# A change to a kernel

A Trainium2 kernel in raw Bass. Each change is traced through the code before it is run; then its result is given, and at the end why.

## The inputs

From the reference program:

~~~python
D_MODEL = 2048
BATCH = 1
SEQ = 256
DEPTH = 2
N_META = 16
HEAD_DIM = 64
SSM_WIDTH = D_MODEL // 2
SSM_GROUP = 16
SSM_GROUPS = SSM_WIDTH // SSM_GROUP
SSM_STATE = 64
FOX_WIDTH = D_MODEL // 4
FOX_HEADS = FOX_WIDTH // HEAD_DIM
DSA_WIDTH = D_MODEL - SSM_WIDTH - FOX_WIDTH
DSA_HEADS = DSA_WIDTH // HEAD_DIM
KV_RANK = D_MODEL // 16
IDX_HEADS = 16
IDX_DIM = 64
TOPK_MAX = 256
ROPE_THETA = 500000.0
ROT_DIM = HEAD_DIM // 4
D_FF = 11 * D_MODEL // 4
CONV_WIDTH = 3
Q_BLOCK = 128
LN_EPS = 1e-5
RMS_EPS = 1e-6
NEG_INF = -1e30
DT_MIN = 0.001
DT_MAX = 0.1
ALPHA = (2.0 * DEPTH) ** 0.25
BETA = (8.0 * DEPTH) ** -0.25
IN_SPLITS = (SSM_WIDTH, FOX_WIDTH, FOX_WIDTH, FOX_WIDTH, FOX_HEADS, DSA_WIDTH, KV_RANK,
             IDX_HEADS * IDX_DIM, IDX_DIM, IDX_HEADS)
IN_WIDTH = sum(IN_SPLITS)
SPLIT_POINTS = tuple(int(s) for s in np.cumsum(IN_SPLITS)[:-1])
GROUP_SPLIT_POINTS = (SSM_WIDTH, SSM_WIDTH + FOX_WIDTH)
kernel_name = 'hybrid_s5_fox_dsa_trunk'
~~~

The reference program's inputs, by name, type and shape:

~~~text
x: float32 [1, 256, 2048]
meta_tokens: float32 [16, 2048]
ln_in_g: float32 [2048]
ln_in_b: float32 [2048]
w_in: float32 [2, 2048, 4312]
ssm_lam_re: float32 [2, 64, 64]
ssm_lam_im: float32 [2, 64, 64]
ssm_log_dt: float32 [2, 64]
ssm_b_re: float32 [2, 64, 64, 16]
ssm_b_im: float32 [2, 64, 64, 16]
ssm_c_re: float32 [2, 64, 16, 64]
ssm_c_im: float32 [2, 64, 16, 64]
ssm_d: float32 [2, 1024]
ssm_glu_w: float32 [2, 1024, 1024]
ssm_glu_b: float32 [2, 1024]
fox_f_bias: float32 [2, 8]
kv_norm_g: float32 [2, 128]
w_kv_up: float32 [2, 128, 1024]
mix_norm_g: float32 [2, 2048]
w_out: float32 [2, 2048, 2048]
ln1_g: float32 [2, 2048]
ln1_b: float32 [2, 2048]
w_up: float32 [2, 2048, 11264]
conv_w: float32 [2, 3, 11264]
conv_b: float32 [2, 11264]
w_down: float32 [2, 5632, 2048]
ln2_g: float32 [2, 2048]
ln2_b: float32 [2, 2048]
~~~

## The kernel

This version passes the check below. Parts that the changes do not touch are left out, as marked.

~~~python
from contextlib import ExitStack
import concourse.bass as bass
import numpy as np
from concourse import mybir
F32 = mybir.dt.float32
F32R = mybir.dt.float32r
ALU = mybir.AluOpType
ACT = mybir.ActivationFunctionType
AX_X = mybir.AxisListType.X
P = 128
D_MODEL, SEQ, N_META, DEPTH = 2048, 256, 16, 2
NT = SEQ + N_META
HEAD = 64
SSM_W, GROUP, STATE = D_MODEL // 2, 16, 64
HEADS = 8
KV_RANK = 128
IDX_HEADS = 16
# ... lines 18 to 20 left out
LN_EPS, RMS_EPS = 1e-5, 1e-6
# ... lines 22 to 24 left out
SCALE = HEAD ** -0.5
TWO_PI_LOW = 6.283185
ROUND = 12582912.0
DT = D_MODEL // P
FT = D_FF // P
UT = SSM_W // P
ST = SSM_W // GROUP * STATE // P
MASK_T = 96
QT = [(s, min(MASK_T, NT - s)) for s in range(0, NT, MASK_T)]
NQ = len(QT)
KB = 4
SLOTS = 4
# ... lines 37 to 42 left out
def first_block(layer, phase):
    names = list(PHASES)
    return layer * BLOCKS_PER_LAYER + sum(PHASES[n][0] * PHASES[n][1] for n in names[:names.index(phase)])
def first_group(layer, phase):
    names = list(PHASES)
    return layer * GROUPS_PER_LAYER + sum(PHASES[n][0] for n in names[:names.index(phase)])
def first_split(layer, phase):
    return layer * SPLIT_PER_LAYER + sum(PHASES[n][0] * PHASES[n][1] for n in SPLIT[:SPLIT.index(phase)])
def first_low(layer, phase):
# ... lines 52 to 68 stand in the diff
LAST_T0 = (N_META - 2, N_META)
UNITS = 2 * HEADS * NQ
S_BANKS = (4, 5, 3)
V_BANKS = (4, 5, 7, 0, 1, 3)
Y_BANKS = (1, 2, 1, 4, 5, 6)
GATE_NORM = 3
FOX_NORM = UNITS // 2 + 3
CONST = {}
_at = 0
for _name, _cols in (("ident", P), ("ones", P), ("perm", P), ("rope_c", NT), ("rope_s", NT), ("time", NT),
                     ("causal", MASK_T), ("sel", 2 * HEADS), ("later", NT // 2)):
# ... lines 80 to 92 left out
def hybrid_trunk(nc, x, stream, consts, params, ssm_b, ssm_c, w_kv, out):
    with ExitStack() as ctx:
# ... lines 95 to 97 left out
        cursor = {"at": base}
        def place(name, shape, dt=F32, at=None):
            size = 4 * int(np.prod(shape[1:]))
            where = cursor["at"] if at is None else at
            t = nc.alloc_sbuf_tensor_at(name, shape, dt, offset=where)
            if at is None:
                cursor["at"] += (size + 31) // 32 * 32
# ... lines 105 to 113 stand in the diff
        rstd, _ = place("rstd", [P, NT])
        low = cursor["at"]
        x_hi, e = place("x_hi", [P, DT, NT], F32R, at=low)
        high = e
# ... lines 118 to 123 left out
        w_lo, e = place("w_lo", [P, SLOTS, KB, 2 * P], F32R, at=e)
        w_lo_end = e
        hsum, _ = place("hsum", [P, 2, NT], at=ffn_end)
        assert e <= nc.sbuf_usable_end, (e, nc.sbuf_usable_end)
        end = nc.sbuf_usable_end
        sq_first, _ = place("sq_first", [P, DT, NT], at=high)
        sq_down, e = place("sq_down", [P, DT, NT], at=w_lo_end)
# ... lines 131 to 137 stand in the diff
        small, e = place("small", [P, 20, ST], at=e)
        ident_r, e = place("ident_r", [P, MASK_T], F32R, at=e)
        causal_r, e = place("causal_r", [P, MASK_T], F32R, at=e)
        sel_r, e = place("sel_r", [P, 2 * HEADS], F32R, at=e)
        mixer_end = e
        sq_out, _ = place("sq_out", [P, DT, NT], at=mixer_end)
        v_tok, e = place("v_tok", [P, 2, NQ, 512], at=mixer_end)
        y_tok, e = place("y_tok", [P, 2, NQ, 512], at=e)
        gate_sq, _ = place("gate_sq", [P, UT, NT], at=e - UT * NT * 4)
# ... lines 147 to 155 left out
        y_at = (end - DT * NT * 4) // 32 * 32
        assert e <= y_at and w_lo_end <= y_at
        y_hi, e = place("y_hi", [P, DT, NT], F32R, at=y_at)
        b_st, e = place("b_st", [P, UT, 2, 4, GROUP], at=mixer_end)
        c_st, e = place("c_st", [P, UT, 2, 4, GROUP], at=e)
# ... lines 161 to 166 stand in the diff
        angle, e = place("angle", [P, ST, PW], at=e)
        mag, e = place("mag", [P, ST, PW], at=e)
        terms, e = place("terms", [P, 2, 8, PW, GROUP], at=e)
        table, e = place("table", [P, 4, 4, NJ], at=e)
# ... lines 171 to 180 stand in the diff
            at, n = CONST[name]
# ... lines 182 to 188 stand in the diff
        def chunk(c):
            return slice(4 * c, 4 * c + 4) if c < PIVOT // 4 else slice(PIVOT + 2 * c - 6, PIVOT + 2 * c - 4)
# ... lines 191 to 199 stand in the diff
        w_loaded = [sem(f"w_loaded{s}") for s in range(SLOTS)]
        block_used = sem("block_used")
        hi_made, in_lo_made, lo_made = sem("hi_made"), sem("in_lo_made"), sem("lo_made")
        psum_free = sem("psum_free")
# ... lines 204 to 214 left out
        p_made, p_read, s_made, y_mm, y_read = (sem(n) for n in ("p_made", "p_read", "s_made", "y_mm", "y_read"))
        gelu_made, sig_made, glu_made, glu_sq, glu_ms, glu_sd, ymul = (sem(n) for n in (
            "gelu_made", "sig_made", "glu_made", "glu_sq", "glu_ms", "glu_sd", "ymul"))
        glu_summed = sem("glu_summed")
        rot_made, roped = sem("rot_made"), sem("roped")
        ckv_sq, ckv_ms, ckv_sd, ckv_normed, kv_mm, kv_made = (sem(n) for n in (
            "ckv_sq", "ckv_ms", "ckv_sd", "ckv_normed", "kv_mm", "kv_made"))
        f_neg, f_exp, f_ln, cum_made = sem("f_neg"), sem("f_exp"), sem("f_ln"), sem("cum_made")
        vt_made, v_made = sem("vt_made"), sem("v_made")
# ... lines 224 to 231 left out
        dve_step = sem("dve_step")
# ... lines 233 to 235 left out
        def _(sp):
            for c in range(4):
                sp.dma_start(h[:, 4 * c:4 * c + 4, :], x[:, 4 * c:4 * c + 4, :]).then_inc(x_loaded[c], 16)
            sp.dma_start(par[:, :], params).then_inc(par_loaded, 16)
# ... lines 240 to 248 stand in the diff
                            src = stream[bass.ds(it * SLOTS + (first + b), 1), :, :].rearrange("a p (k m) -> p (a k) m", k=KB)
                            sp.wait_ge(free, it * SLOTS + (count + b + 1))
                            sp.dma_start(raw[:, b, :, :], src).then_inc(w_loaded[b], 16)
# ... lines 252 to 256 left out
        def _(pool):
            nc.gpsimd.memset(ones[:, :], 1.0).then_inc(ones_made, 1)
            for l in range(DEPTH):
# ... lines 260 to 262 left out
                pool.dma_start(wkv[:, :], w_kv[l]).then_inc(mix_loaded, 16)
                pool.dma_start(b_st[:, :, :, :, :], ssm_b[l]).then_inc(mix_loaded, 16)
                pool.dma_start(c_st[:, :, :, :, :], ssm_c[l]).then_inc(mix_loaded, 16)
                nc.gpsimd.memset(abp[:, :, :, :, :], 0.0).then_inc(zeroed, 1)
                nc.gpsimd.memset(cap[:, :, :, :, :, :], 0.0).then_inc(zeroed, 1)
                nc.gpsimd.memset(kexp[:, :, :, :], 0.0).then_inc(zeroed, 1)
        @block.tensor
        def _(pe):
# ... lines 271 to 287 left out
            def split_block(phase, slot, b, bank, tiles, rhs, ready=None, t0=0):
                lo_w = w_low(phase, slot)
                for kk in range(KB):
                    k = b * KB + kk
                    if ready and k % 2 == 0:
                        pe.wait_ge(*ready(k))
                    hi, lo = (part[:, t0:NT] for part in rhs(k))
                    for j in range(2):
                        acc = ps[:, bank + j, t0:NT]
                        cols = slice(j * P, j * P + P)
                        pe.matmul(acc, lo_w[:, kk, cols], hi, start=k == 0, stop=False)
                        pe.matmul(acc, w_hi[:, slot, kk, cols], lo, start=False, stop=False)
                        mm = pe.matmul(acc, w_hi[:, slot, kk, cols], hi, start=False, stop=k == tiles - 1)
                mm.then_inc(block_used, 1)
# ... lines 302 to 313 left out
            def layer_norm_sums(n):
# ... lines 315 to 318 left out
                mm.then_inc(mean_made, 1)
                pe.wait_ge(sq_summed, n + 1)
                for k in range(4):
# ... lines 322 to 324 left out
                    mm = pe.matmul(ps[:, 6, 0:NT], ones[:, :], tile, start=k == 0, stop=k == 3)
                mm.then_inc(var_made, 1)
            def decay_transposes(l, m):
                pe.wait_ge(abp_made, l * UT + m + 1)
                if l * UT + m:
                    pe.wait_ge(p_read, l * UT + m)
                for i in range(2 * CH):
                    mm = pe.transpose(ps[:, 4 + i // 4, i % 4 * P:i % 4 * P + P],
                                      abp[:, i // 2, i % 2, :, :].rearrange("p e q -> p (e q)"), const("ident"))
# ... lines 334 to 348 stand in the diff
                            rows = slice(32 * e, 32 * e + 32)
                            mm = pe.matmul(ps[:, 4 + e, c * NJ:c * NJ + NJ], abt[rows, s, c, :],
                                           proj[rows, U0 + m, s * NJ:s * NJ + NJ], start=s == 0, stop=s == CH - 1)
                mm.then_inc(p_made, 1)
            def chunk_outputs(l, m):
# ... lines 354 to 396 stand in the diff
                qs, qn = QT[q]
                ke = qs + qn
# ... lines 399 to 402 left out
                if kind == 0:
# ... lines 404 to 407 left out
                    mm = pe.matmul(s[:, qs:ke], ident_r[0:qn, 0:qn], causal_r[0:qn, 0:qn],
# ... lines 409 to 412 left out
                mm.then_inc(score_made, 1)
# ... lines 414 to 435 left out
            def transpose_values(l):
                for n in range(2 * NQ):
                    ks, kn = QT[n % NQ]
                    if n == NQ:
                        pe.wait_ge(roped, ROPES * (l + 1))
# ... lines 441 to 443 left out
                    mm.then_inc(vt_made, 1)
            def index_scores(l, n):
                j, q = n // NQ, n % NQ
                qs, qn = QT[q]
# ... lines 448 to 450 left out
                pe.matmul(ps[0:qn, 4 + n % 4, 0:qs + qn], proj[b, IQ0 + j // 2, qs:qs + qn],
                          proj[b, IK, 0:qs + qn], start=True, stop=True).then_inc(idx_mm, 1)
            def gate_group(l, g):
                pe.wait_ge(psum_free, first_group(l, "glu") + g + 1)
                for b in range(2):
                    n = 2 * g + b
                    pe.wait_ge(w_loaded[n % SLOTS], ((first_block(l, "glu") + n) // SLOTS + 1) * 16)
                    for kk in range(KB):
# ... lines 459 to 465 stand in the diff
                qs, qn = QT[q]
                pe.wait_ge(ynorm, 6 * l + n + 1)
                if n == 2:
                    pe.wait_ge(yt_made, 6 * l + 1)
                for t in range(4):
                    mm = pe.transpose(ps[:, Y_BANKS[n], t * MASK_T:t * MASK_T + qn],
                                      y_tok[0:qn, kind, q, t * P:t * P + P], const("ident", qn, qn))
                mm.then_inc(yt_mm, 1)
            pe.wait_ge(ones_made, 1)
            first_norm_sums()
            for l in range(DEPTH):
                ln = 2 * l + 1
                in_blocks(l, 0, range(4))
                pe.wait_ge(mix_loaded, 64 * (l + 1))
# ... lines 480 to 486 stand in the diff
                            in_blocks(l, step + 1, (0, 1))
                        if 1 <= m <= UT:
# ... lines 489 to 496 left out
                    else:
# ... lines 498 to 505 left out
                        if more:
                            in_blocks(l, step + 1, (2,))
# ... lines 508 to 514 stand in the diff
                transpose_values(l)
                pe.wait_ge(iw_made, l + 1)
                for g in range(4):
                    for n in range(12 * g, 12 * g + 12):
                        if n in (0, 1, 3):
                            pe.wait_ge(v_made, 6 * l + (1, 2, 2, 3)[n])
                        index_scores(l, n)
                    if g == 0:
                        pe.wait_ge(v_made, 6 * (l + 1))
                        pe.wait_ge(gelu_made, l + 1)
                    gate_group(l, g)
                pe.wait_ge(idx_relu, 48 * (l + 1))
                pe.wait_ge(cum_made, l + 1)
                pe.wait_ge(psum_free, first_group(l, "glu") + 4 + 2)
                for n in range(UNITS + 3):
# ... lines 530 to 537 left out
                    if n == GATE_NORM:
# ... lines 539 to 541 left out
                        mm.then_inc(glu_ms, 1)
# ... lines 543 to 555 left out
        def _(act):
# ... lines 557 to 563 left out
            def layer_norm(n, gain, shift):
# ... lines 565 to 574 left out
                for c in range(CHUNKS):
                    act.wait_ge(scaled, CHUNKS * n + c + 1)
                    for k in range(2 * c, 2 * c + 2):
                        last = act.activation(h[:, k, :], h[:, k, :], ACT.Identity, bias=param(shift[0], shift[1] + k),
                                              scale=param(gain[0], gain[1] + k))
                    last.then_inc(h_made, 1)
                    if n < 2 * DEPTH:
                        act.wait_ge(h_made, CHUNKS * n + c + 1)
                        act.activation(x_hi[:, 2 * c:2 * c + 2, :], h[:, 2 * c:2 * c + 2, :], ACT.Copy).then_inc(xhi_made, 1)
            def pivot_square(n, c):
                t = chunk(c)
                act.wait_ge(centered, norm_base(n) + c + 1)
                act.activation(squares_of(n)[:, t, :], h[:, t, :], ACT.Square).then_inc(squared, 1)
# ... lines 588 to 591 left out
            for l in range(DEPTH):
                ln = 2 * l + 1
# ... lines 594 to 613 stand in the diff
                    act.wait_ge(turns_made, n + 1)
# ... lines 615 to 622 left out
                    act.activation(table[:, 0, :, :], turns[:, 1, :, :], ACT.Sin, bias=HALF_PI, scale=-TWO_PI_LOW).then_inc(table_made, 1)
                def read_transposes(m):
                    act.wait_ge(abt_mm, l * UT + m + 1)
                    act.activation(abt[:, :, :, :].rearrange("p s c q -> p (s c q)").rearrange("p (b t) -> p b t", b=2), ps[:, 4:6, :],
                                   ACT.Copy).then_inc(abt_made, 1)
                def read_kernel(m):
# ... lines 629 to 639 stand in the diff
                cast(l, "in", 6)
                cast(l, "in", 7)
                for step in range(STEPS):
# ... lines 643 to 652 stand in the diff
                        act.wait_ge(f_exp, l + 1)
                        act.activation(fgate[:, 1, :], fgate[:, 1, :], ACT.Ln, bias=1.0).then_inc(f_ln, 1)
                    kvs = KV_STEPS.get(step, ())
                    for i in range(4):
# ... lines 657 to 675 stand in the diff
                    act.wait_ge(vt_made, 6 * l + n + 1)
                    act.activation(v_tok[0:kn, n // NQ, n % NQ, :], ps[0:kn, V_BANKS[n], :], ACT.Copy).then_inc(v_made, 1)
                def gate_out(g):
# ... lines 679 to 690 stand in the diff
                        act.wait_ge(idx_mm, l * 48 + n + 1)
                        if n >= 4:
                            act.wait_ge(idx_used, l * 48 + n - 3)
                        act.activation(relu[0:qn, n % 4, 0:qs + qn], ps[0:qn, 4 + n % 4, 0:qs + qn], ACT.Relu,
                                       scale=SCALE).then_inc(idx_relu, 1)
                    gate_out(g)
                gate_out(4)
                def output_squares(kind, q):
                    n = 6 * l + NQ * kind + q
                    qn = QT[q][1]
                    act.wait_ge(o_read, l * UNITS + (kind + 1) * UNITS // 2 - (NQ - 1 - q))
                    if n:
                        act.wait_ge(ysq, n)
                    act.activation(relu[0:qn, 0:2, 0:256], y_tok[0:qn, kind, q, :].rearrange("p (a b) -> p a b", a=2), ACT.Square,
                                   accum_out=stat[0:qn, 3, NQ * kind + q:NQ * kind + q + 1]).then_inc(ysq, 1)
                def output_deviations(kind):
                    act.wait_ge(ysq, 6 * l + NQ * (kind + 1))
                    for q in range(NQ):
                        n = NQ * kind + q
                        qn = QT[q][1]
                        act.activation(stat[0:qn, 4, n:n + 1], stat[0:qn, 3, n:n + 1], ACT.Sqrt, bias=RMS_EPS,
                                       scale=1.0 / 512).then_inc(ysd, 1)
                def high_part(c):
                    if c < 2:
# ... lines 715 to 721 stand in the diff
                        qs, qn = QT[n % NQ]
# ... lines 723 to 725 left out
                        act.activation(probs[0:qn, n % 3, 0:qs + qn], ps[0:qn, S_BANKS[n % 3], 0:qs + qn], ACT.Exp,
                                       bias=stat[0:qn, 0, n % 4:n % 4 + 1], scale=SCALE,
                                       accum_out=stat[0:qn, 1, n % 4:n % 4 + 1]).then_inc(prob_made, 1)
                    if n >= 3:
                        m = n - 3
                        kind, hd, q = m // (HEADS * NQ), m // NQ % HEADS, m % NQ
# ... lines 732 to 734 left out
                        act.activation(y_tok[0:qn, kind, q, hd * HEAD:(hd + 1) * HEAD], ps[0:qn, 7, 0:HEAD], ACT.Copy,
                                       scale=stat[0:qn, 2, m % 4:m % 4 + 1]).then_inc(o_read, 1)
                    if n == GATE_NORM + 2:
                        act.wait_ge(glu_ms, l + 1)
                        act.activation(rstd[:, :], ps[:, 0, 0:NT], ACT.Sqrt, bias=RMS_EPS, scale=1.0 / SSM_W).then_inc(glu_sd, 1)
# ... lines 740 to 799 left out
        def _(dve):
            steps = {"n": 0}
            def mark(ins):
                steps["n"] += 1
                ins.then_inc(dve_step, 1)
                return steps["n"]
# ... lines 806 to 951 left out
            def output_powers(l, m):
# ... lines 953 to 956 left out
                for half in range(2):
                    rows = slice(64 * half, 64 * half + 64)
                    last = dve.tensor_tensor(
                        cap[rows, m % 2, :, :, :, GROUP * half:GROUP * half + GROUP].rearrange("p c e k q -> p (c e) k q"),
                        terms[rows, 0, :, :, :], terms[rows, 1, :, :, :], ALU.add)
                last.then_inc(cap_made, 1)
            def kernel_skip(l, m):
                n = l * UT + m
# ... lines 965 to 971 stand in the diff
                dve.wait_ge(p_made, n + 1)
                dve.wait_ge(table_made, n + 1)
                dve.tensor_tensor(t1, sums, tripled(table[:, 0, :, :], 2, 2), ALU.mult)
# ... lines 975 to 984 stand in the diff
                mark(dve.tensor_tensor(t2[:, :, ::-1, :], z, table[:, 1:3, :, :].rearrange("p k e j -> p e k j"), ALU.mult))
            def make_states(l, m):
# ... lines 987 to 990 left out
                dve.tensor_tensor(states[:, :, :, :], t1, t2, ALU.add).then_inc(s_made, 1)
            dve.memset(rstd[:, :], 0.0).then_inc(psum_free, 2)
            dve.wait_ge(par_loaded, 16)
            layer_norm(0, (0, "in"))
            for l in range(DEPTH):
# ... lines 996 to 1004 left out
                mark(dve.tensor_scalar(sm[9], sm[8], ROUND, ROUND, ALU.add, ALU.subtract))
                after()
                mark(dve.tensor_tensor(sm[3], sm[8], sm[9], ALU.subtract))
# ... lines 1008 to 1015 stand in the diff
                mark(dve.tensor_scalar(flat[1], angle[:, :, :], ROUND, ROUND, ALU.add, ALU.subtract))
                after()
                mark(dve.tensor_tensor(angle[:, :, :], angle[:, :, :], flat[1], ALU.subtract))
# ... lines 1019 to 1047 left out
                after()
                mark(dve.tensor_tensor(sm[15], sm[15], sm[13], ALU.mult))
# ... lines 1050 to 1057 stand in the diff
                mark(dve.tensor_tensor(tmp[1], c_im, zi, ALU.mult))
                mark(dve.tensor_tensor(tmp[2], c_re, zi, ALU.mult))
                mark(dve.tensor_tensor(tmp[3], c_im, zr, ALU.mult))
# ... lines 1061 to 1067 left out
                def rope(r):
                    dve.wait_ge(rot_made, l * ROPES + r + 1)
# ... lines 1070 to 1072 left out
                    dve.tensor_tensor(rope_tile(r), rope_tile(r), side[:, 0, :], ALU.add).then_inc(roped, 1)
# ... lines 1074 to 1145 left out
                for q, (qs, qn) in enumerate(QT):
                    last = dve.tensor_scalar(iw_tok[0:qn, q, 0:24], ps[0:qn, 6, 32 * q:32 * q + 24], IDX_HEADS ** -0.5, None,
                                             ALU.mult)
                last.then_inc(iw_made, 1)
# ... lines 1150 to 1157 stand in the diff
                    acc = work[0:qn, 0, q, 0:qs + qn]
                    src, wt = relu[0:qn, n % 4, 0:qs + qn], iw_tok[0:qn, q, 8 + j:9 + j]
                    dve.wait_ge(idx_relu, l * 48 + n + 1)
                    if j == 0:
                        dve.tensor_scalar(acc, src, wt, None, ALU.mult).then_inc(idx_used, 1)
                    else:
                        dve.wait_ge(idx_used, l * 48 + n - 2)
                        dve.scalar_tensor_tensor(out=acc, in0=src, scalar=wt, in1=acc, op0=ALU.mult,
                                                 op1=ALU.add).then_inc(idx_used, 1)
# ... lines 1167 to 1181 left out
                def sparse_bias():
# ... lines 1183 to 1186 left out
                    for q, (qs, qn) in enumerate(QT):
# ... lines 1188 to 1190 left out
                        last = dve.scalar_tensor_tensor(out=dsa_bias[0:qn, q, qs:qs + qn], in0=work[0:qn, 1, q, qs:qs + qn],
                                                        scalar=-NEG, in1=const("causal", qn, qn), op0=ALU.mult, op1=ALU.add)
                    last.then_inc(bias_made, 1)
# ... lines 1194 to 1201 left out
                def output_read(kind, q):
                    n = kind * NQ + q
# ... lines 1204 to 1216 stand in the diff
                    if n < UNITS:
                        qs, qn = QT[n % NQ]
# ... lines 1219 to 1234 left out
                    if n == 1:
                        dve.wait_ge(glu_sq, 4 * (l + 1))
                        mark(dve.tensor_tensor(gate_sq[:, 4:8, :], gate_sq[:, 4:8, :], gate_sq[:, 0:4, :], ALU.add))
                        after()
                        dve.tensor_tensor(gate_sq[:, 6:8, :], gate_sq[:, 6:8, :], gate_sq[:, 4:6, :], ALU.add).then_inc(glu_summed, 1)
# ... lines 1240 to 1243 left out
                    if n == GATE_NORM + 3:
                        dve.wait_ge(glu_sd, l + 1)
                        mark(dve.reciprocal(rstd[:, :], rstd[:, :]))
# ... lines 1247 to 1253 stand in the diff
                    if n in (GATE_NORM + 13, GATE_NORM + 17):
                        low_y((n - GATE_NORM - 13) // 4)
# ... lines 1256 to 1332 left out
def blocks_of(w):
    k, m = w.shape
    return w.reshape(k // (KB * P), KB, P, m // (2 * P), 2 * P).transpose(3, 0, 2, 1, 4).reshape(-1, P, KB * 2 * P)
# ... lines 1336 to 1338 left out
        at, n = CONST[name]
# ... lines 1340 to 1342 left out
    rot = HEAD // 4
# ... lines 1344 to 1364 left out
def lay_out(i):
    z = np.zeros
    x = feature_major(np.concatenate([i["meta_tokens"], i["x"][0]], 0))
    stream = []
    for l in range(DEPTH):
        w = i["w_in"][l]
# ... lines 1371 to 1377 stand in the diff
        stream.append(blocks_of(i["w_down"][l]))
    params = z((P, PARAM_COLS), np.float32)
# ... lines 1380 to 1412 left out
~~~

## The check

Each version is built for the chip and then run in the instruction-level simulator with its race detector on. The run must end, and the outputs must be finite and agree with the reference within bounds. A version can fail by a data race, a semaphore race, a deadlock, NaN or inf, wrong values, a read of memory that it has not written, or a refusal by the build. The simulator fills memory that was never written with NaN and refuses most reads of bytes that still belong to an earlier tile. The race detector takes semaphore waits and drains, with what follows from them, as order. Queue order serves between TensorE's matmuls and transposes, except in the row-tile case below; on another engine it does not order a compute instruction's write after an earlier compute instruction's read, whatever the distance. It also counts as data races, when nothing orders them, two engines on one PSUM bank and 32-partition quadrant, reads included; two matmuls from different row tiles of one tiling mode into one bank and quadrant; and two Pool instructions in which different Q7 cores both read or both write the same 16 partitions, the cores being counted from each operand's start partition. A wait on an engine's compute instruction covers its earlier compute instructions. Most reads of SBUF or PSUM bytes last written under another tensor's name are refused, padding included.

## Change 1, to the kernel above

~~~diff
--- before.py
+++ after.py
@@ -52,17 +52,17 @@
     mine = ("in",) if phase == "in" else ("out", "up", "down")
     size = {p: PHASES[p][0] * PHASES[p][1] for p in mine}
     return layer * sum(size.values()) + sum(size[p] for p in mine[:mine.index(phase)])
-U0, IQ0, CKV, FFIW, DQ0, FK0, FV0, FQ0, IK, PADT = 0, 8, 16, 17, 18, 22, 26, 30, 34, 35
+U0, CKV, FFIW, IQ0, DQ0, FK0, FV0, FQ0, IK, PADT = 0, 8, 9, 10, 18, 22, 26, 30, 34, 35
 CH = 4
 NJ = NT // CH
 PW = CH + 1
 GROUPS_IN = PHASES["in"][0]
 STEPS = GROUPS_IN + 1
-ROPE_STEPS = {4: (0, 1), 5: (2, 3), 6: (4, 5), 7: (6, 7), 9: (8,), 10: (9, 10), 11: (11, 12), 16: (13, 14), 17: (15, 16)}
+ROPE_STEPS = {5: (0,), 6: (1, 2), 7: (3, 4), 8: (5, 6), 9: (7, 8), 10: (9, 10), 11: (11, 12), 16: (13, 14), 17: (15, 16)}
 ROPES = 17
-MS_STEP = 8
+MS_STEP = 5
 KV_STEPS = {12: (0, 1), 13: (2, 3), 14: (4, 5), 15: (6, 7)}
-GATE_STEP = 10
+GATE_STEP = 8
 IN_BLOCKS = PHASES["in"][0] * PHASES["in"][1]
 CHUNKS = DT // 2
 PIVOT = 3 * DT // 4
@@ -105,9 +105,7 @@
             return t, where + (size + 31) // 32 * 32
         h, _ = place("h", [P, DT, NT])
         x_lo, _ = place("x_lo", [P, DT, NT], F32R, at=base)
-        raw_at = cursor["at"]
         raw, _ = place("raw", [P, SLOTS, KB, 2 * P])
-        in_lo, _ = place("in_lo", [P, SLOTS, KB, 2 * P], F32R, at=raw_at)
         w_hi, _ = place("w_hi", [P, SLOTS, KB, 2 * P], F32R)
         par, _ = place("par", [P, PARAM_COLS])
         ones, _ = place("ones_p", [P, P])
@@ -131,7 +129,8 @@
         assert e <= end, (e, end)
         proj, e = place("proj", [P, 36, NT], at=high)
         kv, e = place("kv", [P, 8, NT], at=e)
-        y_lo = [place("gated_lo", [P, UT, NT], F32R, at=high)[0], place("attended_lo", [P, UT, NT], F32R, at=e)[0]]
+        y_lo = [place("gated_lo", [P, UT, NT], F32R, at=e)[0], place("attended_lo", [P, UT, NT], F32R, at=high)[0]]
+        in_lo = [place("in_lo_a", [P, SLOTS // 2, KB, 2 * P], F32R, at=e)[0]]
         yssm, e = place("yssm", [P, UT, NT], at=e)
         wkv, e = place("wkv", [P, 1024], at=e)
         cst, e = place("cst", [P, CONST_COLS], at=e)
@@ -161,6 +160,8 @@
         abp, e = place("abp", [P, CH, 2, 4, 2 * GROUP], at=e)
         cap, e = place("cap", [P, 2, 2, 4, PW, 2 * GROUP], at=e)
         kexp, e = place("kexp", [P, CH, 4, 2 * GROUP], at=e)
+        more_lo, e = place("in_lo_b", [P, SLOTS // 2, KB, 2 * P], F32R, at=e)
+        in_lo.append(more_lo)
         abt, e = place("abt", [P, CH, 2, P], at=e)
         a_re, e = place("a_re", [P, UT, 2, 4, PW], at=e)
         a_im, e = place("a_im", [P, UT, 2, 4, PW], at=e)
@@ -171,10 +172,10 @@
         turns, e = place("turns", [P, 2, 4, NJ], at=e)
         decay, e = place("decay", [P, 4, 2 * NJ], at=e)
         states, e = place("states", [P, 4, 2, NJ], at=e)
-        rot, e = place("rot", [P, 4, 4, 2, NJ], at=e)
-        side, e = place("side", [P, 2, NT], at=max(e, y_at + UT * NT * 4))
+        rot, e = place("rot", [P, 3, 4, 2, NJ], at=e)
+        side, e = place("side", [P, 2, NT], at=e)
         fgate, e = place("fgate", [8, 2, NT], at=e)
-        cum, e = place("cum", [P, NT], F32R, at=e)
+        cum, e = place("cum", [P, NT], F32R, at=max(e, y_at + UT * NT * 4))
         assert y_at + UT * NT * 4 <= e - NT * 4 and e <= end, (e, end)
         ps = ctx.enter_context(nc.psum_tensor("ps", [P, 8, 512], F32))
         def const(name, rows=P, cols=None):
@@ -182,7 +183,7 @@
             return cst[0:rows, at:at + (cols or n)]
         def rope_tile(r):
             if r < 9:
-                return proj[:, IQ0 + r if r < 8 else IK, :]
+                return proj[:, IQ0 + r - 1 if r else IK, :]
             return proj[:, DQ0 + r - 9, :] if r < 13 else kv[:, r - 13, :]
         def squares_of(n):
             return (sq_down if n % 2 == 0 else sq_out) if n else sq_first
@@ -191,9 +192,9 @@
         def norm_base(n):
             return 5 * n - 1 if n else 0
         def w_low(phase, slot):
-            return (in_lo if phase == "in" else w_lo)[:, slot, :, :]
+            return in_lo[slot // 2][:, slot % 2, :, :] if phase == "in" else w_lo[:, slot, :, :]
         def rope_bank(r):
-            return 0 if r == ROPES - 1 else 3
+            return 2 if r == ROPES - 1 else 7
         def param(name, at, n=1, rows=P):
             o = PARAM[name][0] + at
             return par[0:rows, o:o + n]
@@ -240,9 +241,10 @@
             for b in range(SLOTS):
                 sp.dma_start(raw[:, b, :, :], stream[b].rearrange("p (k m) -> p k m", k=KB)).then_inc(w_loaded[b], 16)
             for l in range(DEPTH):
-                mixer, ffn = first_block(l, "in") + SLOTS, first_block(l, "out") + SLOTS
+                mixer, gates, ffn = (first_block(l, p) + SLOTS for p in ("in", "glu", "out"))
                 end_at = min(first_block(l + 1, "in") + SLOTS, DEPTH * BLOCKS_PER_LAYER)
-                for first, last, free, count in ((mixer, ffn, block_used, mixer - SLOTS),
+                for first, last, free, count in ((mixer, gates, in_lo_made, first_low(l, "in")),
+                                                 (gates, ffn, block_used, gates - SLOTS),
                                                  (ffn, end_at, lo_made, first_low(l, "out"))):
                     with sp.Fori(0, (last - first) // SLOTS) as it:
                         for b in range(SLOTS):
@@ -334,15 +336,25 @@
                 mm.then_inc(abt_mm, 1)
             def chunk_kernel(l, m):
                 pe.wait_ge(cap_made, l * UT + m + 1)
-                if m:
-                    pe.wait_ge(y_read, l * UT + m)
+                pe.wait_ge(p_read, l * UT + m + 1)
                 for c in range(2):
                     for e in range(4):
-                        mm = pe.matmul(ps[32 * e:32 * e + 32, 2, 0:P], abp[:, CH - 1, c, e, :],
+                        mm = pe.matmul(ps[32 * e:32 * e + 32, 6, 0:P], abp[:, CH - 1, c, e, :],
                                        cap[:, m % 2, c, e, 0:CH, :].rearrange("p k q -> p (k q)"), start=c == 0, stop=c == 1)
                 mm.then_inc(k_mm, 1)
             def chunk_sums(l, m):
                 pe.wait_ge(abt_made, l * UT + m + 1)
+                if m:
+                    pe.wait_ge(y_read, l * UT + m)
+                step = 2 * m + 1
+                made = [r for s in range(step) for r in ROPE_STEPS.get(s, ())] + list(ROPE_STEPS.get(step, ()))[0:1]
+                if made:
+                    pe.wait_ge(roped, l * ROPES + max(made) + 1)
+                if step > MS_STEP:
+                    pe.wait_ge(ckv_sd, l + 1)
+                done = [t for s in range(step) for t in KV_STEPS.get(s, ())] + list(KV_STEPS.get(step, ()))[0:1]
+                if done:
+                    pe.wait_ge(kv_made, l * 8 + max(done) + 1)
                 for c in range(2):
                     for s in range(CH):
                         for e in range(4):
@@ -354,43 +366,48 @@
                 pe.wait_ge(skip_made, l * UT + m + 1)
                 pe.wait_ge(s_made, l * UT + m + 1)
                 for k in range(CH):
-                    pe.matmul(ps[:, 2, k * NJ:NT], kexp[:, k, :, :].rearrange("p e q -> p (e q)"),
+                    pe.matmul(ps[:, 6, k * NJ:NT], kexp[:, k, :, :].rearrange("p e q -> p (e q)"),
                               proj[:, U0 + m, 0:(CH - k) * NJ], start=k == 0, stop=False)
                 for r in range(CH):
                     for c in range(2):
                         for e in range(4):
-                            mm = pe.matmul(ps[32 * e:32 * e + 32, 2, r * NJ + 1:r * NJ + NJ], cap[:, m % 2, c, e, r + 1, :],
+                            mm = pe.matmul(ps[32 * e:32 * e + 32, 6, r * NJ + 1:r * NJ + NJ], cap[:, m % 2, c, e, r + 1, :],
                                            states[:, e, c, 0:NJ - 1], start=False, stop=r == CH - 1 and c == 1)
                 mm.then_inc(y_mm, 1)
             def in_blocks(l, g, blocks):
                 if blocks[0] == 0:
-                    pe.wait_ge(psum_free, first_group(l, "in") + g + 2)
+                    pe.wait_ge(psum_free, first_group(l, "in") + g + 1)
                 for b in blocks:
                     pe.wait_ge(in_lo_made, first_low(l, "in") + 4 * g + b + 1)
-                    split_block("in", (first_block(l, "in") + 4 * g + b) % SLOTS, b, 0, DT, x_parts,
+                    split_block("in", (first_block(l, "in") + 4 * g + b) % SLOTS, b, 2 * (g % 2), DT, x_parts,
                                 (lambda k: (xlo_made, CHUNKS * 2 * l + k // 2 + 1)) if g == 0 else None)
             def side_products(l, step, half):
                 ropes, kvs = ROPE_STEPS.get(step, ()), KV_STEPS.get(step, ())
                 if half < len(ropes):
                     r = ropes[half]
-                    if r == 8:
+                    if r == 1:
                         pe.wait_ge(ckv_sd, l + 1)
                     elif r == 13:
                         pe.wait_ge(kv_made, 8 * (l + 1))
+                    if step % 2 and half and step // 2 < UT:
+                        pe.wait_ge(p_read, l * UT + step // 2 + 1)
                     if l * ROPES + r and r < ROPES - 1:
                         pe.wait_ge(roped, l * ROPES + r)
                     pe.matmul(ps[:, rope_bank(r), 0:NT], const("perm"), rope_tile(r), start=True, stop=True).then_inc(rot_made, 1)
                 if step == MS_STEP and half == 1:
-                    pe.wait_ge(roped, l * ROPES + 8)
+                    pe.wait_ge(p_read, l * UT + step // 2 + 1)
+                    pe.wait_ge(roped, l * ROPES + 1)
                     pe.wait_ge(ckv_sq, l + 1)
-                    pe.matmul(ps[:, 3, 0:NT], ones[:, :], side[:, 1, :], start=True, stop=True).then_inc(ckv_ms, 1)
+                    pe.matmul(ps[:, 7, 0:NT], ones[:, :], side[:, 1, :], start=True, stop=True).then_inc(ckv_ms, 1)
                 if half < len(kvs):
                     t = kvs[half]
                     pe.wait_ge(roped, l * ROPES + 13)
                     pe.wait_ge(ckv_normed, l + 1)
+                    if step % 2 and half:
+                        pe.wait_ge(p_read, l * UT + step // 2 + 1)
                     if l * 8 + t:
                         pe.wait_ge(kv_made, l * 8 + t)
-                    pe.matmul(ps[:, 3, 0:NT], wkv[:, t * P:(t + 1) * P], proj[:, PADT, :],
+                    pe.matmul(ps[:, 7, 0:NT], wkv[:, t * P:(t + 1) * P], proj[:, PADT, :],
                               start=True, stop=True).then_inc(kv_mm, 1)
             def scores(l, n):
                 kind, hd, q = n // (HEADS * NQ), n // NQ % HEADS, n % NQ
@@ -459,7 +476,7 @@
                         for j in range(2):
                             k = b * KB + kk
                             mm = pe.matmul(ps[:, 2 * (g % 2) + j, 0:NT], raw[:, n % SLOTS, kk, j * P:j * P + P],
-                                           yssm[:, k, :], start=k == 0, stop=k == 7)
+                                           proj[:, U0 + k, :], start=k == 0, stop=k == 7)
                     mm.then_inc(block_used, 1)
             def output_transposes(l, kind, q):
                 n = kind * NQ + q
@@ -480,7 +497,7 @@
                 for step in range(STEPS):
                     more = step + 1 < GROUPS_IN
                     m = step // 2
-                    pe.wait_ge(psum_free, first_group(l, "in") + min(step, GROUPS_IN - 1) + 1 + 2)
+                    pe.wait_ge(psum_free, first_group(l, "in") + max(step - 1, 0) + 1 + 2)
                     side_products(l, step, 0)
                     if step % 2 == 0:
                         if more:
@@ -508,7 +525,7 @@
                         side_products(l, step, 1)
                         if more:
                             in_blocks(l, step + 1, (3,))
-                pe.wait_ge(p_read, UT * (l + 1))
+                pe.wait_ge(y_read, UT * (l + 1))
                 for q, (qs, qn) in enumerate(QT):
                     mm = pe.transpose(ps[0:qn, 6, 32 * q:32 * q + 24], proj[0:24, FFIW, qs:qs + qn], const("ident", 24, 24))
                 mm.then_inc(iwt_made, 1)
@@ -594,20 +611,21 @@
                 act.activation(small[:, 0, :], param("log_dt", l * ST, ST), ACT.Exp).then_inc(dt_made, 1)
                 cast(l, "in", 4)
                 act.wait_ge(freq_made, l + 1)
-                flat = [rot[:, c, :, :, :].rearrange("p a b t -> p (a b t)")[:, 0:ST * PW].rearrange("p (s k) -> p s k", k=PW)
-                        for c in range(4)]
+                flat = [t.rearrange("p a b t -> p (a b t)")[:, 0:ST * PW].rearrange("p (s k) -> p s k", k=PW)
+                        for t in (rot[:, 0, :, :, :], rot[:, 1, :, :, :], rot[:, 2, :, :, :], states[:, :, :, :])]
                 act.activation(mag[:, :, :], flat[0], ACT.Exp).then_inc(trig_made, 1)
                 act.activation(flat[2], angle[:, :, :], ACT.Sin, scale=TWO_PI_LOW).then_inc(trig_made, 1)
                 act.activation(flat[3], flat[1], ACT.Sin, bias=HALF_PI, scale=-TWO_PI_LOW).then_inc(trig_made, 1)
                 def read_group(g):
                     act.wait_ge(block_used, first_block(l, "in") + 4 * (g + 1))
-                    dst, src = proj[:, 2 * g:2 * g + 2, :], ps[:, 0:2, 0:NT]
+                    bank = 2 * (g % 2)
+                    dst, src = proj[:, 2 * g:2 * g + 2, :], ps[:, bank:bank + 2, 0:NT]
                     if g < UT // 2:
                         dst = dst.rearrange("p m (r j) -> p m r j", r=CH)
                         src = src.rearrange("p m (j r) -> p m r j", r=CH)
                     if 2 * g == CKV:
                         for half in range(2):
-                            act.activation(proj[64 * half:64 * half + 64, IK, :], ps[64:P, 1, 0:NT], ACT.Copy)
+                            act.activation(proj[64 * half:64 * half + 64, IK, :], ps[64:P, bank + 1, 0:NT], ACT.Copy)
                     act.activation(dst, src, ACT.Copy).then_inc(psum_free, 1)
                 def wave_table(m):
                     n = l * UT + m
@@ -629,11 +647,11 @@
                     act.wait_ge(k_mm, l * UT + m + 1)
                     for e in range(4):
                         rows = slice(32 * e, 32 * e + 32)
-                        last = act.activation(kexp[rows, :, e, :], ps[rows, 2, 0:P].rearrange("p (k q) -> p k q", k=CH), ACT.Copy)
+                        last = act.activation(kexp[rows, :, e, :], ps[rows, 6, 0:P].rearrange("p (k q) -> p k q", k=CH), ACT.Copy)
                     last.then_inc(kexp_made, 1)
                 def read_outputs(m):
                     act.wait_ge(y_mm, l * UT + m + 1)
-                    act.activation(yssm[:, m, :].rearrange("p (j r) -> p r j", r=CH), ps[:, 2, 0:NT].rearrange("p (r j) -> p r j", r=CH),
+                    act.activation(proj[:, U0 + m, :].rearrange("p (j r) -> p r j", r=CH), ps[:, 6, 0:NT].rearrange("p (r j) -> p r j", r=CH),
                                    ACT.Copy).then_inc(y_read, 1)
                 cast(l, "in", 5)
                 read_group(0)
@@ -643,10 +661,10 @@
                     m = step // 2
                     if step == STEPS - 1:
                         act.wait_ge(y_read, UT * (l + 1))
-                        act.activation(yssm[:, :, :], yssm[:, :, :], ACT.Gelu_apprx_tanh).then_inc(gelu_made, 1)
-                    if step == MS_STEP:
+                        act.activation(proj[:, 0:UT, :], proj[:, 0:UT, :], ACT.Gelu_apprx_tanh).then_inc(gelu_made, 1)
+                    if step == MS_STEP + 1:
                         act.wait_ge(ckv_ms, l + 1)
-                        act.activation(rstd[:, :], ps[:, 3, 0:NT], ACT.Sqrt, bias=RMS_EPS, scale=1.0 / KV_RANK).then_inc(ckv_sd, 1)
+                        act.activation(rstd[:, :], ps[:, 7, 0:NT], ACT.Sqrt, bias=RMS_EPS, scale=1.0 / KV_RANK).then_inc(ckv_sd, 1)
                     if step == GATE_STEP:
                         act.wait_ge(f_neg, l + 1)
                         act.activation(fgate[:, 1, :], fgate[:, 1, :], ACT.Exp).then_inc(f_exp, 1)
@@ -657,19 +675,19 @@
                         if i % 2 == 0 and kvs:
                             t = kvs[i // 2]
                             act.wait_ge(kv_mm, l * 8 + t + 1)
-                            act.activation(kv[:, t, :], ps[:, 3, 0:NT], ACT.Copy).then_inc(kv_made, 1)
-                        if i == 1 and step % 2 == 0 and 1 <= m <= UT:
+                            act.activation(kv[:, t, :], ps[:, 7, 0:NT], ACT.Copy).then_inc(kv_made, 1)
+                        if i == 2 and step % 2 == 0 and 1 <= m <= UT:
                             read_outputs(m - 1)
-                        if i == 1 and step % 2 == 1 and m < UT:
+                        if i == 3 and step % 2 == 1 and m < UT:
                             read_kernel(m)
                         if step + 1 < GROUPS_IN:
-                            if i == 2:
+                            if i == 3:
                                 read_group(step + 1)
                             if step + 2 < GROUPS_IN:
                                 cast(l, "in", 4 * (step + 2) + i)
                         if i == 1 and step % 2 == 0 and m < UT:
                             wave_table(m)
-                        if i == 2 and step % 2 == 0 and m < UT:
+                        if i == 3 and step % 2 == 0 and m < UT:
                             read_transposes(m)
                 for n in range(6):
                     kn = QT[n % NQ][1]
@@ -679,12 +697,12 @@
                     if g < 4:
                         act.wait_ge(block_used, first_block(l, "glu") + 2 * (g + 1))
                         for j in range(2):
-                            sg = act.activation(proj[:, 2 * g + j, :], ps[:, 2 * (g % 2) + j, 0:NT], ACT.Sigmoid,
+                            sg = act.activation(yssm[:, 2 * g + j, :], ps[:, 2 * (g % 2) + j, 0:NT], ACT.Sigmoid,
                                                 bias=param("glu_b", l * UT + 2 * g + j))
                         sg.then_inc(psum_free, 1)
                     if g:
                         act.wait_ge(glu_made, 4 * l + g)
-                        act.activation(gate_sq[:, 2 * g - 2:2 * g, :], proj[:, 2 * g - 2:2 * g, :], ACT.Square).then_inc(glu_sq, 1)
+                        act.activation(gate_sq[:, 2 * g - 2:2 * g, :], yssm[:, 2 * g - 2:2 * g, :], ACT.Square).then_inc(glu_sq, 1)
                 for g in range(4):
                     for n in range(12 * g, 12 * g + 12):
                         qs, qn = QT[n % NQ]
@@ -715,7 +733,7 @@
                         act.wait_ge(ymul, 2 * l + c + 1)
                     else:
                         act.wait_ge(yt_made, 6 * l + NQ * (c - 1))
-                    src = proj[:, 4 * c:4 * c + 4, :] if c < 2 else yssm[:, 4 * c - 8:4 * c - 4, :]
+                    src = yssm[:, 4 * c:4 * c + 4, :] if c < 2 else proj[:, 4 * c - 8:4 * c - 4, :]
                     act.activation(y_hi[:, 4 * c:4 * c + 4, :], src, ACT.Copy).then_inc(yhi_made, 1)
                 for n in range(UNITS + 3):
                     if n < UNITS:
@@ -965,7 +983,8 @@
                 dve.wait_ge(kexp_made, n + 1)
                 dve.scalar_tensor_tensor(out=kexp[:, 0, :, :], in0=const("ident").rearrange("p (e q) -> p e q", e=4),
                                          scalar=param("d_skip", n), in1=kexp[:, 0, :, :], op0=ALU.mult, op1=ALU.add).then_inc(skip_made, 1)
-            t1, t2, w, z = (rot[:, c, :, :, :] for c in range(4))
+            t1, t2, z = (rot[:, c, :, :, :] for c in range(3))
+            spare = [t1, t2, z, states[:, :, :, :]]
             def turn_sums(l, m):
                 n = l * UT + m
                 sums = ps[:, 4:8, 0:2 * NJ].rearrange("p e (c j) -> p e c j", c=2)
@@ -975,10 +994,10 @@
                 dve.tensor_tensor(t2[:, :, ::-1, :], sums, table[:, 2:4, :, :].rearrange("p k e j -> p e k j"), ALU.mult).then_inc(p_read, 1)
             def scan_sums(l, m):
                 dve.wait_ge(p_read, l * UT + m + 1)
-                mark(dve.tensor_tensor(w, t1, t2, ALU.add))
+                mark(dve.tensor_tensor(t1, t1, t2, ALU.add))
                 after()
                 mark(dve.tensor_tensor_scan(z.rearrange("p e c j -> p (e c j)"), decay[:, :, :].rearrange("p e j -> p (e j)"),
-                                            w.rearrange("p e c j -> p (e c j)"), 0.0, ALU.mult, ALU.add))
+                                            t1.rearrange("p e c j -> p (e c j)"), 0.0, ALU.mult, ALU.add))
             def turn_back():
                 after()
                 dve.tensor_tensor(t1, z, tripled(table[:, 0, :, :], 2, 2), ALU.mult)
@@ -1008,8 +1027,7 @@
                 dve.wait_ge(mix_loaded, 64 * (l + 1))
                 after()
                 powers = spread(const("time")[:, NT // 2:NT // 2 + PW], ST)
-                flat = [rot[:, c, :, :, :].rearrange("p a b t -> p (a b t)")[:, 0:ST * PW].rearrange("p (s k) -> p s k", k=PW)
-                        for c in range(4)]
+                flat = [t.rearrange("p a b t -> p (a b t)")[:, 0:ST * PW].rearrange("p (s k) -> p s k", k=PW) for t in spare]
                 mark(dve.tensor_tensor(angle[:, :, :], tripled(sm[3], PW, 2), powers, ALU.mult))
                 mark(dve.tensor_tensor(flat[0], tripled(sm[1], PW, 2), powers, ALU.mult))
                 after()
@@ -1050,8 +1068,7 @@
                 mark(dve.tensor_tensor(sm[17], sm[17], sm[13], ALU.mult))
                 low_part(l, "in", SLOTS + 1)
                 after()
-                tmp = [rot[:, c, :, :, :].rearrange("p a b t -> p (a b t)")[:, 0:ST * GROUP].rearrange("p (u e q) -> p u e q", u=UT, e=4)
-                       for c in range(4)]
+                tmp = [t.rearrange("p a b t -> p (a b t)")[:, 0:ST * GROUP].rearrange("p (u e q) -> p u e q", u=UT, e=4) for t in spare]
                 zr, zi = (tripled(s4[c], GROUP, 3) for c in (15, 17))
                 c_re, c_im = c_st[:, :, 0, :, :], c_st[:, :, 1, :, :]
                 mark(dve.tensor_tensor(tmp[0], c_re, zr, ALU.mult))
@@ -1150,8 +1167,8 @@
                 dve.wait_ge(iw_made, l + 1)
                 def gate_apply(g):
                     dve.wait_ge(psum_free, first_group(l, "glu") + g + 3)
-                    y2 = proj[:, 2 * g:2 * g + 2, :]
-                    dve.tensor_tensor(y2, y2, yssm[:, 2 * g:2 * g + 2, :], ALU.mult).then_inc(glu_made, 1)
+                    y2 = yssm[:, 2 * g:2 * g + 2, :]
+                    dve.tensor_tensor(y2, y2, proj[:, U0 + 2 * g:U0 + 2 * g + 2, :], ALU.mult).then_inc(glu_made, 1)
                 for n in range(IDX_HEADS * NQ):
                     j, q = n // NQ, n % NQ
                     qs, qn = QT[q]
@@ -1204,13 +1221,13 @@
                     qs, qn = QT[q]
                     dve.wait_ge(yt_mm, 6 * l + n + 1)
                     for t in range(4):
-                        last = dve.tensor_scalar(yssm[:, 4 * kind + t, qs:qs + qn], ps[:, Y_BANKS[n], t * MASK_T:t * MASK_T + qn],
+                        last = dve.tensor_scalar(proj[:, 4 * kind + t, qs:qs + qn], ps[:, Y_BANKS[n], t * MASK_T:t * MASK_T + qn],
                                                  param("mix_g", l * DT + UT + 4 * kind + t), None, ALU.mult)
                         if t == 3:
                             last.then_inc(yt_made, 1)
                 def low_y(c):
                     dve.wait_ge(yhi_made, 4 * l + c + 1)
-                    src = proj[:, 4 * c:4 * c + 4, :] if c < 2 else yssm[:, 4 * c - 8:4 * c - 4, :]
+                    src = yssm[:, 4 * c:4 * c + 4, :] if c < 2 else proj[:, 4 * c - 8:4 * c - 4, :]
                     dve.tensor_tensor(y_lo[c // 2][:, 4 * (c % 2):4 * (c % 2) + 4, :], src, y_hi[:, 4 * c:4 * c + 4, :].bitcast(F32),
                                       ALU.subtract).then_inc(ylo_made, 1)
                 for n in range(UNITS + 2):
@@ -1247,7 +1264,7 @@
                         after()
                     if GATE_NORM + 4 <= n < GATE_NORM + 12:
                         k = n - GATE_NORM - 4
-                        last = dve.scalar_tensor_tensor(out=proj[:, k, :], in0=proj[:, k, :], scalar=param("mix_g", l * DT + k),
+                        last = dve.scalar_tensor_tensor(out=yssm[:, k, :], in0=yssm[:, k, :], scalar=param("mix_g", l * DT + k),
                                                         in1=rstd[:, :], op0=ALU.mult, op1=ALU.mult)
                         if k % 4 == 3:
                             last.then_inc(ymul, 1)
@@ -1371,7 +1388,7 @@
         at = np.cumsum([0, 1024, 512, 512, 512, 8, 512, 128, 1024, 64, 16])
         u, fq, fk, fv, ff, dq, ckv, iq, ik, iw = (w[:, at[n]:at[n + 1]] for n in range(10))
         pad = z((D_MODEL, 64 - 24), np.float32)
-        stream.append(blocks_of(np.concatenate([u, iq, ckv, ff, iw, pad, ik, dq, fk, fv, fq], 1)))
+        stream.append(blocks_of(np.concatenate([u, ckv, ff, iw, pad, ik, iq, dq, fk, fv, fq], 1)))
         stream.append(blocks_of(i["ssm_glu_w"][l]))
         stream.append(blocks_of(i["w_out"][l]))
         stream.append(blocks_of(i["w_up"][l].reshape(D_MODEL, 2, FT, P).transpose(0, 2, 1, 3).reshape(D_MODEL, -1)))
~~~

### Trace

1. The diff, in order.
- Tile indices: CKV 8, FFIW 9, IQ0 10 to 17. ROPE_STEPS, MS_STEP (5) and GATE_STEP (8) move.
- `in_lo` leaves the bytes of `raw`; it becomes `in_lo_a` over `yssm` and `in_lo_b` after `kexp`. `gated_lo` lies over `yssm`, `attended_lo` over `proj`.
- `rot` goes from 4 parts to 3, with `states` as the spare. `side` and `cum` move.
- `rope_bank` goes from 0/3 to 2/7.
- The stream DMA for "in" is now freed by `in_lo_made`.
- PE: kernel and outputs go from bank 2 to bank 6, `in_blocks` alternates banks 0/1 and 2/3, side products go to bank 7, and new waits on `p_read`, `y_read`, `roped`, `ckv_sd`, `kv_made` appear.
- PE: the wait before the `iwt` transposes becomes `y_read`.
- ACT: `read_group` follows the bank, reads move to other values of `i`, outputs land in `proj[U0+m]`, sigmoid goes to `yssm`.
- DVE: the scan now reads its input from `t1`, and `proj`/`yssm` swap in gate, `output_read` and `low_y`.
- Host: columns reordered to u, ckv, ff, iw, pad, ik, iq and so on.

2. Host order against indices. u fills tiles 0 to 7 and ckv tile 8. ff+iw+pad+ik is 8+16+40+64 = 128 columns, tile 9. iq fills 10 to 17, dq 18 to 21, fk 22, fv 26, fq 30. `2 * g == CKV` holds at g=4, where bank+1 carries tile 9 and rows 64:P are ik. The indices agree.

3. Does group double buffering hold? `psum_free` starts at 2, so it is 3+g after group g is read. `in_blocks` waits for `first_group + g + 1`, which means groups up to g-2 are read. Group 2 (banks 0,1) waits for 3, so group 0 is read. Group 16 waits for 17, so group 14 is read. Closed by that wait. The top of a step waits for `max(step - 1, 0) + 3`, groups up to step-1.

4. Are rope sources read out in time? Step 5, r=0 is IK, group 4, waited for. Step 6, r=1,2 are tiles 10,11, group 5. Step 9, r=7,8 are tiles 16,17, group 8. Step 11, r=12 is tile 21, group 10. All are covered by the wait in step 3.

5. Bank 6. `chunk_kernel` waits `p_read` m+1, so DVE has read the sums of chunk m from banks 4 to 7. ACT reads the kernel; `chunk_outputs` waits `skip_made`, which follows `kexp_made`. `chunk_sums(m)` waits `y_read` m, so output m-1 is read. At the end `pe.wait_ge(y_read, UT * (l + 1))` guards the `iwt` transposes. Closed, provided the PE issues `chunk_sums(m)` ahead of `chunk_kernel(m)`; the odd-step lines that call them are left out.

6. Bank 7 inside the steps. `chunk_sums` at step 7 waits for `roped` of steps before 7 and the first rope of step 7: r up to 3, hence `roped` 4. For half 1 of an odd step the side product waits `p_read`. The ms matmul at step 5 waits `p_read` 3 and `roped` 1; ACT reads it at step 6, and r=1 waits `ckv_sd`. At step 13, kv t=3 (half 1) waits `p_read` 7 and `kv_made` 3. r=13 waits `kv_made` 8. Within the steps bank 7 is handed on correctly.

7. Who uses bank 7 after the last step? The last two side products are in step 17: `17: (15, 16)`. r=15 is half 0; it waits `roped` 15 and writes `ps[:, 7, 0:NT]`. DVE's `rope(15)` waits `rot_made` 16 and ends with `.then_inc(roped, 1)`, making `roped` 16. r=16 is half 1, in bank 2; `if l * ROPES + r and r < ROPES - 1` is false for it, so it does not wait for rope 15. Its clause `step // 2 < UT` is 8 < 8, also false.

8. After that PE waits `y_read` 8. ACT raises that count in `read_outputs(7)`, at step 16, after `y_mm` from step 16. It says nothing of rope 15. Then the `iwt` transposes go to bank 6, and `transpose_values(l)` runs with `V_BANKS = (4, 5, 7, 0, 1, 3)`: n=0 in bank 4, n=1 in bank 5, n=2 in bank 7. The only printed rope wait there is `if n == NQ: pe.wait_ge(roped, ROPES * (l + 1))`, at n=3, one transfer too late.

9. Does the old arrangement show why n=3 sufficed? Rope 15 used bank 3 and rope 16 bank 0. V_BANKS visits 0 at n=3 and 3 at n=5, both after the wait. With `rope_bank` now 7, the visit at n=2 precedes it, and V_BANKS is unchanged.

10. Can another wait order them? On PE between r=15 and n=2, the only printed wait is `y_read`; step 17's group wait stands before r=15. `psum_free` is already at its value from group 16, raised by ACT alone. With STEPS-1 = 17 and GROUPS_IN = 17, `more` is false, so `in_blocks` adds none; m=8 gives no chunk work of its own in the printed guards. ACT's `vt_made` waits run the other way. Lines 441 to 443 inside `transpose_values` are left out; they have to carry the transposes into `ps`, whose `mm` is counted by `vt_made`, and nothing printed shows a `roped` wait there.

11. Is the overlap real? Transpose n=2 has kn = 272-192 = 80 partitions, quadrants 0 to 2, of bank 7. Rope 15 covers all 128 partitions, and its product has to be read by VectorE. The Trainium skill's PSUM page says that TensorE writing a bank and quadrant while VectorE reads it is a collision, and that guarding goes by bank and quadrant rather than address. PE queue order covers the r=15 matmul against the transpose, but not DVE's read. Finding: an unordered PE write against a DVE read in bank 7.

12. Bank 2, rope 16: group 15 (banks 2,3) is read by the step 17 wait, and the next user, `gate_group(1)`, comes after `roped` 17 at n=3. Closed.

13. Aliases. `gated_lo` has the size of `yssm` (8704 bytes), and `low_y` writes each element over its own source; the ACT read is before `yhi_made`. The same holds for `attended_lo` over `proj[0:8]`. `in_lo_a` takes 2*4*256*4 = 8192 bytes, inside `yssm`, which is not written before the gate phase. `raw` is refilled after `in_lo_made`, raised once the low part is formed. `read_outputs` writes `proj[U0+m]` after `y_mm`, behind all PE reads of that tile.

14. Space: `in_lo_b` adds 8192 bytes and `rot` loses 2176. The total cannot be formed because placements are left out.

15. Forecast. The one fault found is step 11: the n=2 value transpose enters bank 7 without waiting for rope 15, already in layer 0, and no printed wait orders the two on any schedule. What remains open is the call order of step 5 and the space sum of step 14, neither showing a fault in print. A data race is expected.

Verdict before the run: it fails with a data race (chance of passing: 6 in 100).

### Result

The version failed with a data race.

~~~text
PsumBankConflict: PSUM bank conflict (core 0): DVE READ(ps) and the earlier PE WRITE(ps) both use PSUM bank 7, partitions 0-31, and nothing orders them: the earlier instruction is PE instruction #2363 and engine DVE is only synchronized with PE instructions through #2347.
Prior Instruction I-3045 :  PE Matmult out=[dt.float32@ps_set+3968:[[4096, 80], [1, 128]]] in=[dt.float32@cst_74_set:[[1448, 128], [1, 128]], dt.float32@proj_67_set+8080:[[9792, 128], [1, 80]]] start_tensor_calc=True stop_tensor_calc=True is_transpose=True tile_size=(128, 128) tile_position=(0, 0)  update:S[vt_made]++1
Current Instruction I-14834 : DVE TensorTensor wait:S[rot_made]>=16 out=[dt.float32@side_109_set:[[544, 128], [1, 272]]] in=[dt.float32@ps_set+3584:[[4096, 128], [1, 272]], dt.float32@cst_74_set+656:[[1448, 128], [1, 272]]] op=AluOpType.mult  update:S[dve_step]++1
~~~

## Trying a fix

Step 8 found it, and step 11 named the hazard. Output offset 3968 is bank 7 plus 384, the fourth transpose of n=2; the DVE read at 3584, behind `rot_made` 16, is rope 15 of layer 0. The `roped` wait at n=3 must move to n=2.

~~~diff
--- before.py
+++ after.py
@@ -454,5 +454,5 @@
                 for n in range(2 * NQ):
                     ks, kn = QT[n % NQ]
-                    if n == NQ:
+                    if n == 2:
                         pe.wait_ge(roped, ROPES * (l + 1))
                     for t in range(4):
~~~

At n=2 the wait for `roped` 17 puts both bank 7 reads of rope 15 before the transpose, and it still covers n=3 to 5. Both rope matmuls are already issued by then, so a deadlock is unlikely. The main risk is a later fault that this one hid: the swapped roles of `proj` and `yssm`, or `in_lo_a` and `in_lo_b` against layer 0's last stages, whose placements are partly left out. Chance of passing: 72 in 100.

The patched version passed the check.

The pass bears out the missing `roped` wait; the patched version was not run on a chip. The patch cures the fault and keeps the new banks, but n=2 can no longer overlap ropes 15 and 16; bank 7 alone needs `roped` 16, not 17. "must move to n=2" is too strong: reordering `V_BANKS` so that bank 7 comes at n=3 or later, with the `v_made` waits of `index_scores` refitted, would be another way. "both bank 7 reads" guesses at left-out lines; the message shows one.

## Why change 1 failed

The deciding rule, stated by the check and the Trainium skill's PSUM page, is that two engines on one bank and quadrant need an order between them. Before the change `V_BANKS` came to the banks of ropes 15 and 16 only after the `roped` wait. A chip run could be harmed: collisions return wrong reads, and transposes t=0 to 2 overwrite columns 0 to 271 that DVE reads (not run).

The trace in hindsight. The forecast was right, by the real cause. Steps 7 to 11 decided it. The message confirms bank 7 and 80 partitions, and with them the target of left-out lines 441 to 443.

Two side claims are false. Step 10's "raised by ACT alone": `dve.memset(rstd[:, :], 0.0).then_inc(psum_free, 2)` also raises it, in the printed lines only at the start. Step 13's "behind all PE reads of that tile": `gate_group` reads `proj[:, U0 + k, :]` later, after `gelu_made`, harmlessly.

Step 5's call order rested on left-out lines and step 14's total was not formed; the patched version's pass leaves no fault shown in either.

To carry over. When a change moves a PSUM product to another bank, list the later accesses to that bank in the same quadrants, on every engine. Check that the first of them on each engine is ordered after the product's last read, by a wait or by what follows from other waits. A wait that served the old bank may come too late for the new one.
